# A change to a kernel

A Trainium2 kernel in raw Bass. Each change is traced through the code before it is run; then its result is given, and at the end why.

## The inputs

From the reference program:

~~~python
D_MODEL = 1024
BATCH = 1
SEQ = 512
DEPTH = 1
MEM_LEN = 256
EPS = 1e-6
S5_WIDTH = 512
S5_GROUP = 16
S5_GROUPS = S5_WIDTH // S5_GROUP
S5_STATE = 64
SGU_WIDTH = 1024
SGU_HEADS = 8
SGU_HEAD_DIM = SGU_WIDTH // SGU_HEADS
CHUNK = 128
XATTN_HEADS = 4
XATTN_HEAD_DIM = D_MODEL // XATTN_HEADS
D_FF = ((8 * D_MODEL // 3 + 255) // 256) * 256
OFF_U = S5_WIDTH
OFF_V = OFF_U + SGU_WIDTH
OFF_GA = OFF_V + SGU_WIDTH
OFF_GB = OFF_GA + D_MODEL
IN_COLS = OFF_GB + D_MODEL
DEPTH_2 = 2
HEAD_DIM = 64
BLOCK = 128
ROPE_THETA = 10000.0
FOX_HEADS = 8
DSA_HEADS = 8
IDX_HEADS = 4
IDX_DIM = 64
DSA_TOPK_MAX = 256
RET_HEADS = 8
SWA_Q_HEADS = 8
SWA_KV_HEADS = 2
SWA_WINDOW = 128
N_BRANCH = 4
BRANCH_WIDTH = 8 * HEAD_DIM
D_FF_2 = 2816
CONV_WIDTH = 3
N_IN = sum(COL_SIZES)
_drawn_inputs = setup_inputs
def setup_inputs(seed=0):
    out = dict(first_inputs(seed))
    for name, value in second_inputs(seed + 1).items():
        if name != "x":
            out[name + "_2"] = value
    return out
def setup_inputs(seed=0):
    import zlib
    import numpy as np
    out = dict(_drawn_inputs(seed))
    spreads = {}
    factors = {'s5_lam_re': 64.0,
     'sgu_ln_g': 6.073,
     'sgu_ln_b': 6.312,
     'sgu_bias': 3.577,
     'xattn_norm_g': 8.0,
     'mem_norm_g': 6.455,
     'forget_bias_2': 31.544,
     'ret_norm_2': 5.306,
     'attn_sinks_2': 59.47,
     'conv_b_2': 4.88,
     'final_norm_2': 7.737,
     'ffn_norm_g': 6.608,
     'ffn_norm_2': 3.678}
    for name, (base, spread) in spreads.items():
        noise = np.random.default_rng([zlib.crc32(name.encode()), seed]).standard_normal(out[name].shape)
        drawn = base * np.exp(spread * noise) if base else spread * noise
        out[name] = __import__('jax').numpy.asarray(drawn.astype(out[name].dtype))
    for name, factor in factors.items():
        out[name] = (out[name] * factor).astype(out[name].dtype)
    return out
~~~

## The kernel

This version passes the check below. Parts that the changes do not touch are left out, as marked.

~~~python
from contextlib import ExitStack
import numpy as np
import concourse.bass as bass
from concourse import mybir
ALU = mybir.AluOpType
ACT = mybir.ActivationFunctionType
F32 = mybir.dt.float32
F32R = mybir.dt.float32r
AXX = mybir.AxisListType.X
P = 128
T = 512
NB = T // P
# ... lines 13 to 20 left out
HD = 64
# ... lines 22 to 25 left out
GROUPS, STATE, CHAN = 32, 64, 16
# ... lines 27 to 57 left out
PRIMED = 1
class Ring:
    def __init__(self):
        self.slot, self.split, self.before, self.landed, self.units = {}, {}, {}, {}, {}
        self.room, self.split_room = {}, {}
        at = before = 0
# ... lines 64 to 108 left out
PAIRS = 4
ATTEND = [(br, i, b) for br in ("fox", "dsa") for i in range(PAIRS) for b in (3, 1, 2, 0)]
SLIDE = [("swa", i, b) for i in range(PAIRS) for b in (3, 1, 2, 0)]
STEPS = ATTEND + SLIDE
AHEAD = 3
TILE_AT = {3: 0, 1: 1024, 2: 1536, 0: 2304}
def keys_of(s):
    br, _, b = STEPS[s]
# ... lines 117 to 124 left out
OUTS = {"fox": 0, "dsa": PAIRS, "ret": 2 * PAIRS, "swa": 3 * PAIRS}
ALL_OUTS = 4 * PAIRS
class Weave:
    def __init__(self, names, first, steps, taken):
        self.units = [(name, u) for name, n in names for u in range(n)]
        self.first, self.its = first, list(range(-AHEAD, steps + 1))
# ... lines 131 to 133 left out
    def begun(self, it):
        return sum(self.taken[x] for x in self.its if x < it)
    def at(self, it):
        return self.units[self.begun(it):self.begun(it) + self.taken[it]]
    def has(self, it):
        return 0 <= it < self.steps
WEAVE_A = Weave([("bqC", 8), ("bkC", 8), ("bvC", 8), ("bqD", 8), ("bgC", 8)], 0, len(ATTEND),
                lambda it: 2 if it <= 2 else 1 if it < len(ATTEND) - 1 else 0)
# ... lines 142 to 147 stand in the diff
    def __init__(self):
        self.half, self.before = {}, {}
        last, count = 1, [0, 0]
        for stage, l, jobs in [("a", 0, JOBS_FIRST)] + [("b", l, JOBS_LAYER + JOBS_DOWN[l]) for l in range(LAYERS)]:
# ... lines 152 to 160 left out
    def nth(self, name, l=0, i=0):
# ... lines 162 to 212 left out
def two_blocks(nc, I, out):
    ring, jobs = Ring(), Jobs()
    ds = bass.ds
    with ExitStack() as ctx:
# ... lines 217 to 222 left out
        S = Signals()
        landed = [S[f"weights_landed{s}"] for s in range(SLOTS)]
        weights_high, weights_split = S["weights_high"], S["weights_split"]
# ... lines 226 to 240 left out
        C, at = {}, 0
# ... lines 242 to 249 left out
        qz = sb("qz", 2, T)
# ... lines 251 to 253 left out
        def A(at, *shape, of=arena):
            n = int(np.prod(shape))
            v = of[:, at:at + n]
            if len(shape) == 2:
                v = v.rearrange("p (a b) -> p a b", b=shape[1])
            elif len(shape) == 3:
                v = v.rearrange("p (a b c) -> p a b c", b=shape[1], c=shape[2])
            return v
        def banks(h, n=4, w=T):
            return ps[h][:, 0:n * T].rearrange("p (a b) -> p a b", b=T)[:, :, 0:w]
        def R(at, *shape):
            return A(at, *shape, of=arena_split)
        def plainly(v):
            return v.bitcast(F32)
# ... lines 268 to 281 left out
        masks, same = s5k[:, 264:392].rearrange("p (d k) -> p d k", d=2), s5k[:, 392:408]
# ... lines 283 to 296 left out
        zuH, zuL = R(18432, KD, T), R(10240, KD, T)
        gates_a = {"ga0": A(4096, 4, T), "gb0": A(6144, 4, T), "ga1": A(8192, 4, T), "gb1": A(6144, 4, T)}
        merged_a = A(14336, KD, T)
        merged_aH, merged_aL = [R(4096, 4, T), R(0, 4, T)], R(14336, KD, T)
        mH, mL = R(22528, KD, M), R(8192, KD, M)
        xq, xk, xv = A(10240, KD, T), A(2048, KD, M), A(4096, 2, D)
        xp, xpT, xoH, xoL = A(14336, 2, NB, M), A(16384, 2, 2, T), R(18432, KD, T), R(22528, KD, T)
        taps_kept = nc.dram_tensor("taps_kept", (QUARTERS, P, 15 * CHAN), F32, kind="Internal").ap()
# ... lines 305 to 311 left out
        rms_first = A(17920, T)
        x_scaled, x_squares = A(0, NB, D), A(10240, NB, D)
        token_rms = stat[:, 112:116]
        ffH, ffL = R(0, NF, T), R(11264, NF, T)
        sg_a, ff_raw = A(22528, 2, 2, T), A(24576, 2, 2, T)
# ... lines 317 to 323 stand in the diff
        yCH, yCL, yDH, yDL = R(19456, NB, T), R(21504, NB, T), R(4096, NB, T), R(23552, NB, T)
        fx, fe, fF = A(13568, T), A(14080, T), A(14592, T)
        forget_kept = nc.dram_tensor("forget_kept", (LAYERS, H, T), F32, kind="Internal").ap()
        relu, score = A(19456, NB, T), [None, A(16128, 256), A(16384, 384), A(16768, 512)]
        ret_probs, decay, gsq = A(13312, 2, 2, 1280), A(23552, 4, T), A(19456, NB, T)
        gate_b, merged_b = [A(17408, 4, T), A(8192, 4, T), A(11264, 4, T)], A(13312, KD, T)
        merged_bH, merged_bL = [R(11264, 4, T), R(0, 4, T)], R(13312, KD, T)
        out_high, out_rest = {"fox": yAH, "dsa": yBH, "swa": yDH}, {"fox": yAL, "dsa": yBL, "swa": yDL}
        def logits(s, p):
            n = keys_of(s)[1]
            return A(13312 + TILE_AT[STEPS[s][2]] + p * n, n) if s < len(ATTEND) else A(13312 + s % 4 * 512 + p * 256, n)
# ... lines 335 to 339 left out
        S_AT, T_AT, O_AT = (0, T), 2 * T, 3 * T
        conv = A(22528, 2, 4, T)
        o_out = A(0, NB, D)
        ftm = sb("ftm", NB, H)
# ... lines 344 to 350 stand in the diff
            eng.wait_ge(weights_used, ring.at(ring.before, name, ring.units[name] - 1, l, i) + 1)
        def bank_free(name, j, l=0):
            if j == 3:
                return drained[jobs.half[name]], jobs.nth(name, l)
            first = (3 * len(BY_BANK_A) + 3 * len(BY_BANK_B) * l + 3 * BY_BANK_B.index(name)) if name in BY_BANK_B else \
                3 * BY_BANK_A.index(name)
            return S["bank_read"], first + j + 1
# ... lines 358 to 361 left out
        def read_out(eng, name, l=0, i=0):
            eng.wait_ge(drained[jobs.half[name]], jobs.nth(name, l, i) + 1)
        def lin(w, r0, c0):
            return lambda u: [(slice(0, 512), w[ds(r0 + u * P, P), ds(c0, 512)])]
        block = ctx.enter_context(nc.Block())
        @block.sync
        def _(sp):
            rows = I["x"].rearrange("(b p) d -> p b d", p=P)
            sp.dma_start(vrow[V_MIX:V_MIX + KD, 0, :], I["mix_norm_g"].rearrange("(r p) -> r p", p=P)).then_inc(S["mix_gain_loaded"], 16)
            for b in range(NB):
                sp.dma_start(x_in[:, b, :], rows[:, b, :]).then_inc(S[f"x_loaded{b}"], 16)
# ... lines 373 to 391 left out
            for n in range(2):
                to = bnat[n].rearrange("p (e j) c -> p e j c", j=4)
                for g in range(2):
                    for j in range(4):
                        sp.dma_start(to[STATE * g:STATE * g + STATE, :, j, :], b_rows[n][g][j]).then_inc(S["s5_b_loaded"], 16)
            woven_cols = {"azv0": 1536, "azv1": 2048, "azu0": 512, "azu1": 1024, "aga0": 2560, "agb0": 3584}
            def spread_taps(q):
# ... lines 399 to 403 left out
                rows = taps_kept[q].rearrange("(x c) w -> c x w", c=CHAN)
                for s in range(CHUNK):
                    sp.dma_start(taps_in[q % 2][CHAN * s:CHAN * s + CHAN, :, :],
                                 rows[:, :, (7 - s) * CHAN:(15 - s) * CHAN]).then_inc(S["s5_taps_spread"], 16)
# ... lines 408 to 434 left out
            def layer_vecs(l):
                if l:
                    sp.wait_ge(S["merged_b"], PRIMED + l * 6)
# ... lines 438 to 450 left out
            for l in range(LAYERS):
# ... lines 452 to 462 left out
                def partners(name, buf, n):
                    read_out(sp, name, l)
                    sp.wait_ge(S["roped"], PRIMED + l * 5 + n)
                    for r in range(0, P, 32):
                        sp.dma_start(part[r:r + 32, :, :], buf[r ^ 32:(r ^ 32) + 32, :, :]).then_inc(S["partners"], 16)
                roped = {"qB": ("bmix1", mix1, 0), "kA": ("bqB", qB, 1), "vC": ("bqC", qC, 2), "qD": ("bkC", kC, 3)}
# ... lines 469 to 516 left out
            rows = out.rearrange("(b p) d -> p b d", p=P)
            for g, b in ((0, 0), (0, 1), (1, 0), (0, 2), (1, 1), (0, 3), (1, 2), (1, 3)):
                sp.wait_ge(S[("first_rows_ready", "rows_ready")[g]], b + 1)
                sp.dma_start(rows[:, b, 512 * g:512 * g + 512], o_out[:, b, 512 * g:512 * g + 512]).then_inc(S["stored"], 16)
            sp.wait_ge(S["stored"], 16 * 2 * NB)
        @block.tensor
        def _(pe):
# ... lines 524 to 528 left out
            def unit(o, name, k, act, l=0, i=0, n=T, tokens=None, cols=512, ready=None, chunked=False, into=None, part=range(4)):
# ... lines 530 to 534 left out
                high, rest = act(k)
                for j in range(tokens) if tokens else part:
# ... lines 537 to 539 left out
                    if chunked:
                        dst = o[:, j * T:j * T + T]
                        of = [v.rearrange("p (m a) -> p a m", a=4)[:, j] for v in (high, rest)]
# ... lines 543 to 618 left out
            for n, at in enumerate((10, 1, 2, 3)):
                for g in range(2):
                    rows = slice(32 * g, 32 * g + 32)
# ... lines 622 to 785 left out
            def projected(units):
                for k in units:
                    if k == 0:
                        fill("axo0")
                    unit(ps[1], "axo0", k, split(xoH, xoL), ready=lambda k: (drained[0], jobs.nth(f"axv{k // 2}") + 1))
# ... lines 791 to 825 left out
            for l in range(LAYERS):
# ... lines 827 to 859 left out
                o = fill("bft", l)
                pe.wait_ge(S["forget_sum"], l + 1)
                for b in range(NB):
                    mm = pe.transpose(o[:, b * H:b * H + H], fF[0:H, b * P:b * P + P], ident[0:H, 0:H])
# ... lines 864 to 875 stand in the diff
                        mix2[:, j, MVD + i // 2 * HD:MVD + i // 2 * HD + HD]
                def scores(s):
                    br, i, b = STEPS[s]
                    k0, n = keys_of(s)
                    if s == 0:
# ... lines 881 to 886 stand in the diff
                    mm.then_inc(S["heads_scores"], 1)
                def turn(s, second):
                    if second and turns_of(s) == 1:
                        return
                    n = keys_of(s)[1]
                    first = turns_before(s) + second
                    if not second:
                        pe.wait_ge(S["heads_normed"], nth + s + 1)
                    if first:
                        pe.wait_ge(S["heads_turned_read"], l * TURNS + first)
                    at = T_AT
                    for p in ((0, 1) if turns_of(s) == 1 else (int(second),)):
                        for k in range(0, n, P):
                            mm = pe.transpose(half[:, at:at + P], logits(s, p)[:, k:k + P], ident)
                            at += P
                    mm.then_inc(S["heads_turned"], 1)
                def values(s):
                    br, i, b = STEPS[s]
                    k0, n = keys_of(s)
                    pe.wait_ge(S["heads_turned_read"], l * TURNS + turns_before(s + 1))
                    if s % 4 == 0:
                        pe.wait_ge(S["heads_out_read"], PRIMED + l * ALL_OUTS + OUTS[br] + i)
# ... lines 909 to 933 left out
                for it in WEAVE_A.its:
                    if it + AHEAD == PAIRS * NB:
                        pe.wait_ge(S["roped"], PRIMED + l * 5 + 2)
# ... lines 937 to 939 left out
                def ret_scores(i, banks_of=(0, 1, 2)):
                    for m in banks_of:
# ... lines 942 to 946 left out
                        for j, n, at, _ in bank:
                            for p in range(2):
                                rows = slice(HD * p, HD * p + HD)
# ... lines 950 to 952 left out
                def ret_out(i):
# ... lines 954 to 956 left out
                    else:
                        pe.wait_ge(S["heads_out_read"], PRIMED + l * ALL_OUTS + OUTS["ret"] + max(i - 1, 1))
# ... lines 959 to 966 left out
                pe.wait_ge(S["roped"], PRIMED + l * 5 + 4)
                pe.wait_ge(S["heads_scores_read"], nth + len(ATTEND))
# ... lines 969 to 983 left out
                pe.wait_ge(S["roped"], PRIMED + l * 5 + 5)
                pe.wait_ge(S["heads_out_read"], PRIMED + l * ALL_OUTS + OUTS["ret"] + 3)
# ... lines 986 to 989 left out
                pe.wait_ge(S["heads_out_read"], PRIMED + l * ALL_OUTS + ALL_OUTS)
# ... lines 991 to 1044 left out
        def _(act):
# ... lines 1046 to 1049 left out
            def round_units(name, l, i, units, cols):
                for u in units:
# ... lines 1052 to 1056 left out
                    act.activation(wH[:, p, 0:cols], slot[:, s, 0:cols], ACT.Copy).then_inc(weights_high, 1)
# ... lines 1058 to 1068 left out
            def early_high(name, gains, k, l=0):
                act.activation(nH[:, k, :], hT[:, k, :], ACT.Copy, scale=gains[:, k:k + 1]).then_inc(S["early_high"], 1)
# ... lines 1071 to 1083 left out
            def round_normed(name, k, l=0, first=None):
                act.wait_ge(S["normed_chunk"], split_chunks(name, l) + k + 1)
                if first:
                    act.wait_ge(weights_used, ring.at(ring.before, first, k, l, 0) + 1)
                act.activation(nH[:, k, :], staged(name, k), ACT.Copy).then_inc(S["normed_high"], 1)
# ... lines 1089 to 1097 left out
            R = [row[0:64, n, :] for n in range(20)]
# ... lines 1099 to 1246 left out
            act.activation(yH, y, ACT.Copy).then_inc(S["ya_high"], 1)
# ... lines 1248 to 1272 left out
            act.activation(mH, mT, ACT.Copy).then_inc(S["mem_high"], 1)
            def round_merged(c, ready, merged, high, signal):
                act.wait_ge(*ready)
                act.activation(high[c], merged[:, 4 * c:4 * c + 4, :], ACT.Copy).then_inc(signal, 1)
# ... lines 1277 to 1320 left out
            def x_exp(h):
                act.wait_ge(S["x_max"], h + 1)
                p, half = h % 2, jobs.half[f"axs{h}"]
                for b in range(NB):
                    at = p * 2 * T + b * M
                    ins = act.activation(xp[:, p, b, :], ps[half][:, at:at + M], ACT.Exp, scale=float((D // 4) ** -0.5),
                                         bias=stat[:, 64 + 4 * p + b:65 + 4 * p + b], accum_out=stat[:, 72 + 4 * p + b:73 + 4 * p + b])
# ... lines 1328 to 1331 left out
            def x_outs(h):
                act.wait_ge(S["x_out"], h + 1)
                act.activation(xoH[:, 2 * h:2 * h + 2, :], pair_banks(h), ACT.Copy).then_inc(S["xo_high"], 1)
# ... lines 1335 to 1343 left out
            act.activation(xq[:, 4:6, :], banks(1)[:, 0:2, :], ACT.Copy).then_inc(S["xq_read"], 1)
# ... lines 1345 to 1365 left out
            def round_ff(raw, g):
                act.activation(ffH[:, ds(g * 2, 2), :], raw, ACT.Copy).then_inc(S["ff_high"], 1)
# ... lines 1368 to 1400 left out
            for l in range(LAYERS):
                ahead("bmix1", l)
                if l == 0:
# ... lines 1404 to 1413 left out
                    act.activation(rms[:, :], ps[h][:, T:2 * T], ACT.Sqrt, bias=eps_square, scale=1.0 / D).then_inc(S["token_root"], 1)
# ... lines 1415 to 1424 left out
                act.wait_ge(S["roped"], PRIMED + l * 5 + 1)
                for r in (0, HD):
                    ins = act.activation(kII[r:r + HD, :], mix1[HD:P, 2, :], ACT.Copy)
                ins.then_inc(S["kk_copied"], 1)
                def index_relu(b):
                    act.wait_ge(S["index_dots"], l * 3 + b)
                    act.wait_ge(S["index_scored"], PRIMED + l * 3 + b - 1)
# ... lines 1432 to 1438 left out
                index_relu(3)
                round_units("bqA", l, 0, [2], 512)
                act.wait_ge(S["forget_turned"], l * 2 + 1)
                h = jobs.half["blf"]
# ... lines 1443 to 1449 stand in the diff
                ins.then_inc(S["kk_copied"], 1)
                done(act, "bqB", l)
                evac(qB, banks(jobs.half["bqB"]), jobs.half["bqB"], scale=HD ** -0.5)
                others("bqA", l)
# ... lines 1454 to 1457 left out
                act.activation(fe[0:H, :], fe[0:H, :], ACT.Ln, bias=ones[0:H, 0:1]).then_inc(S["forget_log"], 1)
                ahead("bkA", l)
                done(act, "bqA", l)
                evac(Q, banks(jobs.half["bqA"]), jobs.half["bqA"], scale=HD ** -0.5)
# ... lines 1462 to 1464 left out
                evac(K, banks(jobs.half["bkA"]), jobs.half["bkA"])
# ... lines 1466 to 1475 left out
                nth = l * len(STEPS)
                def exps(s):
                    act.wait_ge(S["heads_max"], nth + s + 1)
# ... lines 1479 to 1484 left out
                def turned(s, second):
# ... lines 1486 to 1488 left out
                    act.wait_ge(S["heads_turned"], l * TURNS + turns_before(s) + second + 1)
                    if s >= 4 and not second:
                        act.wait_ge(S["heads_out"], nth + s - 3)
                    wide_n = 2 * n if turns_of(s) == 1 else n
                    to = n if second else 0
                    act.activation(probs_turned(s)[:, to:to + wide_n], half[:, T_AT:T_AT + wide_n], ACT.Copy)\
                        .then_inc(S["heads_turned_read"], 1)
                def out_high_part(s):
                    br, i, _ = STEPS[s]
                    act.wait_ge(S["heads_out"], nth + s + 1)
                    act.activation(out_high[br][:, i, :], half[:, O_AT:O_AT + T], ACT.Copy).then_inc(S["heads_high"], 1)
                def woven(weave, it, then, ended):
                    first = 4 if it == -AHEAD else min(weave.begun(it - 1) + 4, len(weave.units) + len(then))
# ... lines 1502 to 1505 left out
                    s = weave.first + it
# ... lines 1507 to 1521 left out
                        out_high_part(s - 1)
                    if weave.has(it + AHEAD - 1):
                        exps(s + AHEAD - 1)
                def mixer_read(name):
# ... lines 1526 to 1531 stand in the diff
                        evac_by_bank(kC, h, scale=HD ** -0.5)
                    elif name == "bvC":
                        act.wait_ge(S["fox_biased"], l * 16 + 16)
                        evac_by_bank(vC, h)
                    elif name == "bqD":
                        act.wait_ge(S["heads_out"], nth + 16)
                        evac_by_bank(qD, h, scale=HD ** -0.5)
                    else:
                        act.wait_ge(S["heads_scores_read"], nth + len(ATTEND))
                        evac_by_bank(gC, h)
                def decays(i):
                    for p in range(2):
# ... lines 1544 to 1552 stand in the diff
                    elif it == len(ATTEND) - 1:
                        decays(1)
                for i in range(PAIRS):
                    act.wait_ge(S["ret_out"], l * PAIRS + i + 1)
                    act.activation(otm[:, i, :], ps[i % 2][:, O_AT:O_AT + T], ACT.Copy).then_inc(S["heads_out_read"], 1)
                    if i + 2 < PAIRS:
                        decays(i + 2)
                    if i == 1:
                        read_out(act, "bgC", l)
                        act.activation(gC, gC, ACT.Silu).then_inc(S["gc_ready"], 1)
# ... lines 1563 to 1583 left out
                for it in WEAVE_S.its:
                    woven(WEAVE_S, it, then, gate_read)
                    if it == -AHEAD:
                        act.wait_ge(S["group_var"], l + 1)
                        act.activation(stat[:, 0:32], stat[:, 32:64], ACT.Sqrt, bias=eps, scale=1.0 / HD).then_inc(S["group_std"], 1)
                    if it == TURN_C + 1:
                        act.wait_ge(S["yc_ready"], l + 1)
                        act.activation(yCH, gC, ACT.Copy).then_inc(S["yc_high"], 1)
# ... lines 1592 to 1671 left out
        def _(dve):
            link = Chain(dve, S["dve_step"])
            dve.sem_inc(S["topk_step"], 3)
            for name in ("heads_out_read", "roped", "index_scored", "merged_b"):
                dve.sem_inc(S[name], PRIMED)
# ... lines 1677 to 1683 left out
            def split_norm(name, gains, l=0, ks=range(KD), between=None, at=1):
                first = split_chunks(name, l)
                def whole_chunk(k):
                    if k >= 3:
                        dve.wait_ge(S["normed_split"], first + k - 2)
# ... lines 1689 to 1692 left out
                for k in ks:
                    dve.wait_ge(S["normed_high"], first + k + 1)
                    dve.tensor_tensor(nL[:, k, :], staged(name, k), plainly(nH[:, k, :]), ALU.subtract).then_inc(S["normed_split"], 1)
# ... lines 1696 to 1699 left out
            def early_rest(name, gains, k, l=0):
                dve.wait_ge(S["early_high"], early_chunks(name, l) + k + 1)
                dve.scalar_tensor_tensor(out=nL[:, k, :], in0=hT[:, k, :], scalar=gains[:, k:k + 1], in1=plainly(nH[:, k, :]),
                                         op0=ALU.mult, op1=ALU.subtract).then_inc(S["early_split"], 1)
            def rest(part, whole_value, high):
                return dve.tensor_tensor(part, whole_value, plainly(high), ALU.subtract)
            def add_into(sem, n, to, other):
                dve.tensor_tensor(to, to, other, ALU.add).then_inc(sem, 1)
# ... lines 1708 to 1751 left out
            R = [row[0:64, n, :] for n in range(20)]
# ... lines 1753 to 1823 left out
            for n in range(2):
                ins = dve.tensor_tensor(lam[n], lam[n], lam_size, ALU.mult)
# ... lines 1826 to 1854 left out
            def inputs_matrix(q):
# ... lines 1856 to 1862 left out
                first = mark(dve.tensor_tensor(t[0], l_im, b_im, ALU.mult))
                dve.tensor_tensor(v[1], l_re, b_im, ALU.mult)
                second = mark(dve.tensor_tensor(t[1], l_im, b_re, ALU.mult))
# ... lines 1866 to 1870 left out
            def outputs_matrix(q):
# ... lines 1872 to 1878 left out
                first = mark(dve.tensor_tensor(t[0], l_im, c_im, ALU.mult))
                dve.tensor_tensor(w[1], l_im, c_re, ALU.mult)
                second = mark(dve.tensor_tensor(t[1], l_re, c_im, ALU.mult))
# ... lines 1882 to 1898 left out
            def scan(q):
# ... lines 1900 to 1904 left out
                first = mark(dve.tensor_tensor(pr[1], im, rot_sin, ALU.mult))
                dve.tensor_tensor(pr[2], im, rot_cos, ALU.mult)
                second = mark(dve.tensor_tensor(pr[3], re, rot_sin, ALU.mult))
# ... lines 1908 to 1926 left out
                whole = mark(ins)
# ... lines 1928 to 1930 left out
                first = mark(dve.tensor_tensor(pr[2], pr[3], rot_sin, ALU.mult))
# ... lines 1932 to 1934 left out
                second = mark(dve.tensor_tensor(pr[3], pr[3], rot_cos, ALU.mult))
                if q:
                    dve.wait_ge(S["s5_out"], q)
                for n, (a, b, op, ready) in enumerate(((pr[0], pr[2], ALU.subtract, first), (pr[3], pr[1], ALU.add, second))):
# ... lines 1939 to 1941 left out
                    ins = dve.tensor_tensor(xs[:, 1, n, :, 0:CHUNKS - 1], a[:, 1, :, 1:CHUNKS], b[:, 1, :, 1:CHUNKS], op)
# ... lines 1943 to 1980 left out
            rest(yL[:, 0:3, :], y[:, 0:3, :], yH[:, 0:3, :]).then_inc(S["ya_split"], 1)
# ... lines 1982 to 1988 left out
            rest(yL[:, 3, :], y[:, 3, :], yH[:, 3, :]).then_inc(S["ya_split"], 1)
# ... lines 1990 to 1995 left out
            rest(yL, y, yH).then_inc(S["ya_split"], 1)
# ... lines 1997 to 1999 left out
            for g in range(2):
                dve.wait_ge(S["sv_done"], g + 1)
                half = jobs.half[f"asv{g}"]
                for h in range(4):
                    ins = dve.tensor_tensor(svt[:, h, :].rearrange("p (b t) -> p b t", t=P),
# ... lines 2005 to 2009 left out
            for g in range(2):
                half = slice(4 * g, 4 * g + 4)
                link(dve.tensor_copy(zuH[:, half, :], zu[:, half, :]))
                rest(zuL[:, half, :], zu[:, half, :], zuH[:, half, :]).then_inc(S["yb_split"], 1)
# ... lines 2014 to 2024 left out
            for c in range(2):
                sums = merged_a[:, 4 * c:4 * c + 4, :]
                if c:
                    inverse_root("ass_mem", n=M)
                    for k in range(KD):
                        ins = dve.scalar_tensor_tensor(out=mT[:, k, :], in0=mT[:, k, :], scalar=vec0[:, V_MEM + k:V_MEM + k + 1],
# ... lines 2031 to 2033 left out
                    rest(mL, mT, mH).then_inc(S["mem_split"], 1)
# ... lines 2035 to 2043 left out
            rest(merged_aL[:, 4:8, :], merged_a[:, 4:8, :], merged_aH[1]).then_inc(S["merged_split1"], 1)
# ... lines 2045 to 2064 left out
            def x_rest(h):
                dve.wait_ge(S["xo_high"], h + 1)
                half, two = jobs.half[f"axv{h}"], slice(2 * h, 2 * h + 2)
                rest(xoL[:, two, :], pair_banks(h), xoH[:, two, :]).then_inc(drained[half], 1)
# ... lines 2069 to 2092 left out
            def ff_rest(raw, g, n):
                dve.wait_ge(S["ff_high"], n + 1)
                rest(ffL[:, ds(g * 2, 2), :], raw, ffH[:, ds(g * 2, 2), :]).then_inc(S["ff_split"], 1)
# ... lines 2096 to 2114 left out
            for l in range(LAYERS):
                def scaled_mix():
                    done(dve, "bmix1", l)
                    h = jobs.half["bmix1"]
                    dve.tensor_tensor(mix1, banks(h), all_rms(NB), ALU.mult).then_inc(drained[h], 1)
# ... lines 2120 to 2126 left out
                def rope(name, buf, n, ops=(0, 1, 2)):
# ... lines 2128 to 2134 left out
                    if 2 in ops:
                        dve.tensor_tensor(buf, buf, part, ALU.add).then_inc(S["roped"], 1)
# ... lines 2137 to 2143 left out
                for b in range(1, NB):
# ... lines 2145 to 2150 left out
                    dve.tensor_tensor(score[b], score[b], C["cmask"][:, T - n:T], ALU.add).then_inc(S["index_scored"], 1)
                dve.wait_ge(S["index_scored"], PRIMED + l * 3 + 3)
                def take_best(first, rounds):
                    plain(dve)
                    with dve.Fori(0, rounds) as r:
                        before = l * (6 * TOPK // 8) + first * 6 + r * 6
# ... lines 2157 to 2165 left out
                take_best(0, TOPK // 16)
                dve.wait_ge(S["forget_log"], l + 1)
                steps = link
                steps(dve.tensor_scalar(fx[0:H, :], fx[0:H, :], 0.0, None, ALU.min))
# ... lines 2170 to 2179 stand in the diff
                link(ins)
                if l == 0:
                    read_out(dve, "bss_at")
                    link(dve.reciprocal(rms_first, rms_first))
                    dve.wait_ge(S["normed_split"], split_chunks("bss_at") + KD)
                    for k in range(KD):
                        ins = dve.scalar_tensor_tensor(out=hT[:, k, :], in0=hT[:, k, :], scalar=vec0[:, V_FIN + k:V_FIN + k + 1],
# ... lines 2187 to 2189 left out
                nth = l * len(STEPS)
                def biased(s):
                    br, i, b = STEPS[s]
# ... lines 2193 to 2195 left out
                    for p in range(2):
                        h = 2 * i + p
                        ins = dve.scalar_tensor_tensor(out=logits(s, p), in0=C["cmask"][:, T - n:T], scalar=ftm[:, b, h:h + 1],
                                                       in1=fb[:, h, 0:n], op0=ALU.add, op1=ALU.subtract)
                    ins.then_inc(S["fox_biased"], 1)
                def inverse(s):
                    total = step_stat(72, s)
                    dve.wait_ge(S["heads_probs"], nth + s + 1)
                    if STEPS[s][0] == "swa":
                        link(dve.tensor_tensor(total, total, step_stat(88, s), ALU.add))
                    dve.reciprocal(step_stat(80, s), total).then_inc(S["heads_inverse"], 1)
                def maxima(s):
                    br, i, b = STEPS[s]
                    n = keys_of(s)[1]
                    if br == "fox":
                        dve.wait_ge(S["fox_biased"], l * 16 + s + 1)
                    elif s >= 4:
                        dve.wait_ge(S["heads_turned"], l * TURNS + turns_before(s - 3))
# ... lines 2214 to 2221 stand in the diff
                def normed(s):
                    dve.wait_ge(S["heads_inverse"], nth + s + 1)
                    inv = step_stat(80, s)
                    for p in range(2):
                        ins = dve.tensor_scalar(logits(s, p), logits(s, p), inv[:, p:p + 1], None, ALU.mult)
                    ins.then_inc(S["heads_normed"], 1)
                def negated(s):
                    br, i, _ = STEPS[s]
                    dve.wait_ge(S["heads_scores_read"], nth + s + 1)
                    mx = step_stat(64, s)
                    if br == "swa":
# ... lines 2233 to 2237 left out
                def out_rest_part(s):
                    br, i, _ = STEPS[s]
                    dve.wait_ge(S["heads_high"], l * 12 + s // 4 + 1)
                    rest(out_rest[br][:, i, :], half[:, O_AT:O_AT + T], out_high[br][:, i, :]).then_inc(S["heads_out_read"], 1)
# ... lines 2242 to 2258 left out
                dve.wait_ge(S["forget_rows"], 16 * PAIRS * (l + 1))
                pieces = {0: ("bqB", qB, 1, [0]), 1: ("bqB", qB, 1, [1]), 3: ("bqB", qB, 1, [2]),
                          7: ("bqC", qC, 2, [1]), 9: ("bqC", qC, 2, [2]),
                          13: ("bkC", kC, 3, [0]), 15: ("bkC", kC, 3, [1]), 17: ("bkC", kC, 3, [2]),
                          26: ("bqD", qD, 4, [0]), 27: ("bqD", qD, 4, [1]), 28: ("bqD", qD, 4, [2])}
                def weigh_retained(i):
                    dve.wait_ge(S["ret_decay"], l * PAIRS + i + 1)
                    if i >= 2:
                        dve.wait_ge(S["ret_out"], l * PAIRS + i - 1)
                    for m, bank in enumerate(forward):
                        dve.wait_ge(S["ret_scores"], l * 12 + 3 * i + m + 1)
                        for j, n, at, to in bank:
                            for p in range(2):
                                ins = dve.tensor_tensor(ret_probs[:, i % 2, p, to:to + n], ps[p][:, at:at + n],
                                                        decay[:, i % 2 * 2 + p, 0:n], ALU.mult)
                        ins.then_inc(S["ret_scores_read"], 1)
                for it in WEAVE_A.its:
                    if it == len(ATTEND):
                        weigh_retained(0)
# ... lines 2278 to 2283 stand in the diff
                mean, var = stat[:, 0:32], stat[:, 32:64]
                steps = link
                dve.wait_ge(S["heads_out_read"], PRIMED + l * ALL_OUTS + OUTS["swa"])
                steps(dve.tensor_reduce(mean, grouped, AXX, ALU.add))
                steps(dve.tensor_scalar(mean, mean, 1.0 / HD, None, ALU.mult))
                dve.tensor_tensor(grouped, grouped, wide(mean, HD), ALU.subtract).then_inc(S["group_centred"], 1)
                for it in WEAVE_S.its:
                    woven(WEAVE_S, it)
                    if it == -AHEAD:
                        dve.wait_ge(S["group_squared"], l + 1)
                        dve.tensor_reduce(var, gsq.rearrange("p i (g d) -> p (i g) d", d=HD), AXX, ALU.add).then_inc(S["group_var"], 1)
                    if it == -AHEAD + 2:
                        dve.wait_ge(S["group_std"], l + 1)
                        steps(dve.reciprocal(mean, mean))
                        dve.tensor_tensor(grouped, grouped, wide(mean, HD), ALU.mult).then_inc(S["group_normed"], 1)
                    if it == TURN_C:
# ... lines 2300 to 2302 left out
                        for c in range(NB):
                            ins = dve.scalar_tensor_tensor(out=gC[:, c, :], in0=ps[h][:, c * T:c * T + T],
# ... lines 2305 to 2311 left out
                    if it == TURN_C + 2:
                        dve.wait_ge(S["yc_high"], l + 1)
                        rest(yCL, gC, yCH).then_inc(S["yc_split"], 1)
                gate_of = 0
                for c in range(2):
                    for n in range(4):
# ... lines 2318 to 2328 left out
                        if n:
                            dve.tensor_tensor(sums, sums, gate, ALU.add).then_inc(S["merged_b"], 1)
                            dve.wait_ge(S["merged_b"], PRIMED + l * 6 + c * 3 + n)
                        dve.sem_inc(drained[h], 1)
                dve.wait_ge(S["merged_b_high"], l * 2 + 2)
                rest(merged_bL[:, 4:8, :], merged_b[:, 4:8, :], merged_bH[1]).then_inc(S["merged_split1"], 1)
# ... lines 2335 to 2346 left out
                def conv_group(g):
# ... lines 2348 to 2350 left out
                    for shift, at in ((1, W_C1), (2, W_C0)):
                        for j in range(4):
                            ch = g * 2 + (j if j < 2 else NF + j - 2)
                            ins = dve.scalar_tensor_tensor(out=conv[:, p, j, shift:T], in0=src[:, j * T:j * T + T - shift],
# ... lines 2355 to 2393 left out
        def _(pool):
            def rests(name, l=0, i=0, cols=512, units=None):
                for u in units or range(ring.units[name]):
                    s, p = ring.slot[(name, u)], ring.split[(name, u)]
                    pool.wait_ge(weights_high, ring.at(ring.before, name, u, l, i) + 1)
                    pool.tensor_tensor(wL[:, p, 0:cols], slot[:, s, 0:cols], plainly(wH[:, p, 0:cols]), ALU.subtract)\
                        .then_inc(weights_split, 1)
# ... lines 2401 to 2412 left out
            pool.memset(qz[:, :, :], 0.0).then_inc(S["s5_zeros_set"], 1)
# ... lines 2414 to 2424 left out
            rests("azv0", units=range(3, KD))
            for name in ("azv1", "azu0", "azu1", "aga0", "agb0", "aglu"):
                rests(name)
            pool.wait_ge(S["ws_turned"], 1)
            rows = I["mem"].rearrange("(b p) d -> p b d", p=P)
            for b in range(2):
                pool.dma_start(mem_in[b], rows[:, b, :]).then_inc(S["mem_loaded"], 16)
            for name in ("aga1", "apa0", "apa1"):
                rests(name)
            pool.dma_start(consts[:, 2 * P:], I["consts"][:, 2 * P:N_CONSTS]).then_inc(S["tables_loaded"], 16)
            for name in ("apb0", "agb1", "apb1"):
                rests(name)
            pool.wait_ge(S["merged_a_high"], 1)
            pool.tensor_tensor(merged_aL[:, 0:4, :], merged_a[:, 0:4, :], plainly(merged_aH[0]), ALU.subtract)\
                .then_inc(S["merged_split0"], 1)
            for name in ("wo", "wk", "wv", "wq", "xo"):
                for g in range(2):
                    rests(f"a{name}{g}")
            for name in [f"aup{g}" for g in range(NG)] + ["adn0", "adn1"]:
                rests(name)
            for l in range(LAYERS):
                rests("bmix1", l)
                rests("bmix2", l, cols=MIX2)
                for name in ("qB", "qA", "kA", "vA", "qC", "kC", "vC", "qD", "gC"):
                    rests("b" + name, l)
                for name in ("gt0a", "gt1a", "gt2a", "br0a", "br1a", "br2a", "gt3a", "br3a"):
                    rests("b" + name, l)
                for n in range(4):
                    rests(f"bgt{n}b", l)
                    rests(f"bbr{n}b", l)
                pool.wait_ge(S["merged_b_high"], l * 2 + 1)
                pool.tensor_tensor(merged_bL[:, 0:4, :], merged_b[:, 0:4, :], plainly(merged_bH[0]), ALU.subtract)\
                    .then_inc(S["merged_split0"], 1)
                rests("bwo0", l)
                rests("bwo1", l)
                for name in [f"bup{g}" for g in range(NG)] + ["bdn0", "bdn1"]:
                    rests(name, l)
# ... lines 2462 to 2488 left out
~~~

## The check

Each version is built for the chip and then run in the instruction-level simulator with its race detector on. The run must end, and the outputs must be finite and agree with the reference within bounds. A version can fail by a data race, a semaphore race, a deadlock, NaN or inf, wrong values, a read of memory that it has not written, or a refusal by the build. The simulator fills memory that was never written with NaN and refuses most reads of bytes that still belong to an earlier tile.

## Change 1, to the kernel above

~~~diff
--- before.py
+++ after.py
@@ -142,6 +142,7 @@
 WEAVE_S = Weave([("bgt0a", 8), ("bgt1a", 8), ("bgt2a", 8), ("bbr0a", 4)], len(ATTEND), len(SLIDE),
                 lambda it: 0 if it == 2 else 1 if it in (-1, 1) or 7 <= it < 15 else 2)
 TURN_C = 1
+STACK_AT = (9, 11, 17, 21)
 BY_BANK_A = ["azv1", "azu0", "azu1", "aga0", "agb0", "aglu"]
 BY_BANK_B = ["bkC", "bvC", "bqD", "bgC", "bret", "btC", "bgt1a", "bgt2a", "bbr0a"]
 class Jobs:
@@ -317,7 +318,8 @@
         Q, K, V, qB = A(0, NB, T), A(2048, NB, T), A(4096, NB, T), A(6144, NB, T)
         mix1, mix2 = A(8192, NB, T), A(10240, NB, MIX2)
         qC, kC, vC, qD, gC = A(8192, NB, T), A(19456, NB, T), A(21504, NB, T), A(4096, NB, T), A(11264, NB, T)
-        kBB, kII, kDD, selb = A(11264, T), A(17408, T), qz, A(11776, 1280)
+        kBH, kBL, kII, kDD, selb = R(11056, T), R(11568, T), A(17408, T), qz, A(12080, 1152)
+        stack = [R(18432, 2, T), R(26624, 2, T)]
         fb, part = A(19456, H, T), A(23552, NB, T)
         otm = A(8192, PAIRS, T)
         yAH, yAL, yBH, yBL = R(0, NB, T), R(2048, NB, T), R(6144, NB, T), R(25600, NB, T)
@@ -344,7 +346,8 @@
         sink = sb("sink", H)
         both = sb("both", KD)
         fbias = sb("fbias", 1)
-        SEL_AT = (0, 128, 384, 768)
+        SEL_AT = (None, 0, 256, 640)
+        STACKED = 1 + PAIRS
         forward = [[(0, 512, 0, 0)], [(1, 384, 512, 512), (3, 128, 896, 896)], [(2, 256, 1024, 1024)]]
         ret_at = {j: to for bank in forward for j, _, _, to in bank}
         def done(eng, name, l=0, i=0):
@@ -864,12 +867,11 @@
                 mm.then_inc(S["forget_turned"], 1)
                 some("bvA", [5, 6, 7], tokens=NB)
                 half = ps[1]
-                queries = {"fox": Q, "dsa": qB, "swa": qD}
+                queries = {"fox": Q, "swa": qD}
                 nth = l * len(STEPS)
                 def keys_at(br, i, p, k0, n):
                     rows = slice(HD * p, HD * p + HD)
-                    return K[rows, i, k0:k0 + n] if br == "fox" else kBB[rows, k0:k0 + n] if br == "dsa" else \
-                        kDD[rows, i // 2, k0:k0 + n]
+                    return K[rows, i, k0:k0 + n] if br == "fox" else kDD[rows, i // 2, k0:k0 + n]
                 def values_at(br, i, p, j):
                     at = (2 * i + p) * HD
                     return V[:, j, at:at + HD] if br == "fox" else mix2[:, j, MVB:MVB + HD] if br == "dsa" else \
@@ -881,6 +883,14 @@
                         pe.wait_ge(drained[1], jobs.nth("bbr1a", l))
                     elif s != len(ATTEND):
                         pe.wait_ge(S["heads_scores_read"], nth + s)
+                    if br == "dsa":
+                        pe.wait_ge(S["stack_rest"], l * STACKED + 1 + i + 1)
+                        for p in range(2):
+                            for m, keys in enumerate((kBH, kBL)):
+                                mm = pe.matmul(half[:, S_AT[p]:S_AT[p] + n], stack[i % 2][:, p, b * P:b * P + P], keys[:, 0:n],
+                                               start=(m == 0), stop=(m == 1))
+                        mm.then_inc(S["heads_scores"], 1)
+                        return
                     for p in range(2):
                         mm = pe.matmul(half[:, S_AT[p]:S_AT[p] + n], queries[br][HD * p:HD * p + HD, i, b * P:b * P + P],
                                        keys_at(br, i, p, k0, n), start=True, stop=True)
@@ -1443,7 +1453,8 @@
                 evac(fx[0:H, :], ps[h][0:H, 0:T], h, ACT.Identity, bias=fbias[0:H, :])
                 round_units("bqA", l, 0, [3], 512)
                 for r in (0, HD):
-                    act.activation(kBB[r:r + HD, :], mix1[0:HD, 2, :], ACT.Copy)
+                    ins = act.activation(kBH[r:r + HD, :], mix1[0:HD, 2, :], ACT.Copy)
+                ins.then_inc(S["stack_high"], 1)
                 for g in range(2):
                     for r in (0, HD):
                         ins = act.activation(kDD[r:r + HD, g, :], mix1[HD * g:HD * g + HD, 3, :], ACT.Copy)
@@ -1526,6 +1537,7 @@
                     done(act, name, l)
                     h = jobs.half[name]
                     if name == "bqC":
+                        act.wait_ge(S["stack_rest"], l * STACKED + 1)
                         evac_by_bank(qC, h)
                     elif name == "bkC":
                         act.wait_ge(S["fox_biased"], l * 16 + 8)
@@ -1544,9 +1556,20 @@
                         ins = act.activation(decay[:, i % 2 * 2 + p, :], C["dist"], ACT.Exp,
                                              scale=C["logdecay"][:, 2 * i + p:2 * i + p + 1])
                     ins.then_inc(S["ret_decay"], 1)
+                def stack_high(i):
+                    if i == 0:
+                        act.wait_ge(S["roped"], PRIMED + l * 5 + 2)
+                    if i >= 2:
+                        act.wait_ge(S["heads_scores"], nth + 4 * PAIRS + 4 * (i - 1))
+                    for p in range(2):
+                        rows = slice(HD * p, HD * p + HD)
+                        ins = act.activation(stack[i % 2][rows, p, :], qB[rows, i, :], ACT.Copy)
+                    ins.then_inc(S["stack_high"], 1)
                 after = [("bgt0a", u) for u in range(4)]
                 for it in WEAVE_A.its:
                     woven(WEAVE_A, it, after, mixer_read)
+                    if it in STACK_AT:
+                        stack_high(STACK_AT.index(it))
                     if it == len(ATTEND) - 2:
                         act.wait_ge(S["roped"], PRIMED + l * 5 + 5)
                         decays(0)
@@ -2170,10 +2193,16 @@
                 steps(dve.tensor_tensor(fx[0:H, :], fx[0:H, :], fe[0:H, :], ALU.subtract))
                 dve.tensor_tensor_scan(fF[0:H, :], ones[0:H, 0:1].to_broadcast([H, T]), fx[0:H, :], 0.0, ALU.mult, ALU.add)\
                    .then_inc(S["forget_sum"], 1)
+                def stack_rest(n, to, whole, high):
+                    dve.wait_ge(S["stack_high"], l * STACKED + n + 1)
+                    for at, value, part_of in zip(to, whole, high):
+                        ins = rest(at, value, part_of)
+                    ins.then_inc(S["stack_rest"], 1)
+                first, second = slice(0, HD), slice(HD, P)
+                stack_rest(0, (kBL[first, :], kBL[second, :]), [mix1[first, 2, :]] * 2, [kBH[first, :]] * 2)
                 take_best(TOPK // 16, TOPK // 16)
                 dve.wait_ge(S["topk_step"], (l + 1) * (6 * TOPK // 8) + 3)
                 dve.wait_ge(S["kk_copied"], l * 2 + 2)
-                dve.tensor_copy(selb[:, 0:P], C["cmask"][:, T - P:T])
                 for b in range(1, NB):
                     at = SEL_AT[b]
                     ins = dve.tensor_scalar(selb[:, at:at + (b + 1) * P], score[b], GONE, NEG, ALU.not_equal, ALU.mult)
@@ -2214,8 +2243,8 @@
                     dve.wait_ge(S["heads_scores"], nth + s + 1)
                     mx = step_stat(64, s)
                     for p in range(2):
-                        bias = logits(s, p) if br == "fox" else selb[:, SEL_AT[b]:SEL_AT[b] + n] if br == "dsa" else \
-                            C["band"][:, 2 * P - n:2 * P]
+                        bias = logits(s, p) if br == "fox" else C["band"][:, 2 * P - n:2 * P] if br == "swa" else \
+                            selb[:, SEL_AT[b]:SEL_AT[b] + n] if b else C["cmask"][:, T - P:T]
                         ins = dve.tensor_tensor_reduce(logits(s, p), half[:, S_AT[p]:S_AT[p] + n], bias, 1.0, -3e38,
                                                        ALU.add, ALU.max, mx[:, p:p + 1])
                     ins.then_inc(S["heads_scores_read"], 1)
@@ -2278,6 +2307,11 @@
                     woven(WEAVE_A, it, ("bqC", qC, 2, [0]) if it == 6 else None)
                     if it in pieces:
                         rope(*pieces[it])
+                    if it - 1 in STACK_AT:
+                        i = STACK_AT.index(it - 1)
+                        of = stack[i % 2]
+                        stack_rest(1 + i, (of[second, 0, :], of[first, 1, :]), (qB[first, i, :], qB[second, i, :]),
+                                   (of[first, 0, :], of[second, 1, :]))
                 for i in range(1, PAIRS):
                     weigh_retained(i)
                 grouped = otm.rearrange("p i (g d) -> p (i g) d", d=HD)
~~~

### Trace

**Step 1. Inventory, in diff order.**
- Constant `STACK_AT = (9, 11, 17, 21)`.
- Addresses: `kBB` gives way to `kBH` (11056) and `kBL` (11568); `selb` moves to 12080 with 1152 columns; `stack` gets 18432 and 26624.
- `SEL_AT = (None, 0, 256, 640)`, `STACKED = 5`.
- PE: "dsa" leaves `queries` and `keys_at`; a dsa branch in `scores` waits on `stack_rest` and runs two matmuls per head into `half` at 0 and T.
- ACT: the copy to `kBH` increments `stack_high`; `bqC` evacuation waits on `stack_rest`; `stack_high(i)` is new.
- DVE: `stack_rest(n, ...)` is new; the `cmask` copy into `selb` goes; `maxima` chooses its bias anew; four calls follow the ropes.

**Step 2. Do the small buffers fit?** `mix2` starts at 10240 with 4 rows of MIX2. Its contents by the input sizes are one 64-wide value head, two 64-wide value heads, 4 index weights and at most 8 forget columns: at most 204, so 816 columns, ending at 11056. The definition of MIX2 is left out; this count meets `kBH` exactly. `kBH` is 11056..11568, `kBL` 11568..12080, `selb` 12080..13232, and `logits` begin at 13312. For `selb`, b=1 takes 0..256, b=2 256..640, b=3 640..1152. All fit.

**Step 3. Does b=0 lose its mask?** The copied content was `C["cmask"][:, T - P:T]`, and `maxima` now reads that slice directly for dsa with b=0, n=128. The conditional reads fox, then swa, then `selb` if b, else `cmask`. The `None` is never indexed in printed lines.

**Step 4. Is the arithmetic whole?** For head 0, rows 0..63 of `stack[..][:, 0]` hold the high part (ACT) and rows 64..127 the rest (DVE, from `qB[first] - of[first, 0]`). For head 1, the halves swap. `kBH` and `kBL` hold the same key in both halves. Summed over 128 rows and m=0,1: (qH+qL)·kH + (qH+qL)·kL, the full product. Both halves of all operands are written. `start=(m == 0)` opens each group; head 0 and head 1 use different banks, n ≤ 512. Dropping `k0` needs k0=0 for dsa: `SEL_AT` spans (b+1)*P keys, and n=512 at b=3 leaves no other start.

**Step 5. Operand legality.** The DVE subtraction for head 0 reads both inputs from partition 0 and writes from 64; for head 1 both start at 64. The Trainium skill's VectorE page warns of two SBUF inputs in different quadrants; here both match. The `kBL` inputs both start at 0. The new matmul operands are split-typed views written by ACT and DVE through those same views, as `nH` and `nL` are.

**Step 6. Counts.** Per layer `stack_high` gets 1 + 4, `stack_rest` 1 + 4, matching 5. Layer 0: `stack_rest(0)` waits 1; `stack_rest(1+i)` waits i+2; PE waits i+2. Layer 1: first wait 6, pair 3 waits 10, and ten is the total. `kk_copied` keeps both increments.

**Step 7. Can the new waits lock?** Scores run at it+3, shown by `if it + AHEAD == PAIRS * NB` before the wait for roped qB.
- i=0: ACT at 9 waits `roped` +2, given by DVE at it=3. DVE rest at 10; PE needs it at 13.
- i=1: ACT 11, DVE 12, PE 17.
- i=2: ACT at 17 waits `heads_scores` 20, meaning step 19, PE at 16. DVE 18, PE needs it at 21.
- i=3: ACT at 21 waits 24, step 23, PE at 20. DVE 22, PE 25.

Every wait looks back. ACT's kBH copy precedes `forget_log`, which DVE awaits before `stack_rest(0)`.

**Step 8. Are the sources still alive?** `qC` overlays `mix1`; its evacuation now waits `l * STACKED + 1`, after DVE's read. `yBH` overlays `qB` with the same pair index; ACT writes it after `heads_out` of pair i, which follows scores of pair i, which waited for that pair's rest. `gC` (11264..13312) waits `heads_scores_read` 32, hence after the last read of `kBH`, `kBL` and `selb`.

**Step 9. Is 18432..19456 free for stack[0]?** `logits` end at 15872; `ret_probs` end at 18432; `rms_first` ends at 18432; `fb` begins at 19456. `gate_b[0]` (17408..19456) reads a job finished in the slide phase, after step 27's scores on PE. The address of `probs_turned` is left out; four tiles of 2560 columns after 15872 would end at exactly 18432. Reuse: `stack_high(2)` waits for pair 0's four scores, and DVE follows ACT through `stack_high`.

**Step 10. Is 26624..27648 free for stack[1]?** `conv` ends at 26624, `part` at 25600. But `yBL` is 25600..27648, so `yBL[:, 2, :]` is exactly `stack[1][:, 0, :]`, and `yBL[:, 3, :]` is head 1's half. Pair 3 uses stack[1]. DVE writes `yBL[:, 2, :]` in `out_rest_part(27)`; PE reads stack[1] in scores 28..31. Steps 28..30 are issued at it 25..27. Scores 31, at it=28, is the close one.

**Step 11. What orders step 31's read before that write?** `out_rest_part(27)` waits `heads_high`, which waits `heads_out` for step 27. That alone covers scores 31 only if PE issues them before values(27). Otherwise DVE's own `maxima(31)`, with `dve.wait_ge(S["heads_scores"], nth + s + 1)`, must come first in its iteration 28. ACT's printed `out_high_part(s - 1)` places the output work at it=28, the iteration in which maxima(31) is due. The bodies of PE's and DVE's `woven` are left out, so neither order is visible; a maxima-first order on DVE closes it. `yBL[:, 3, :]` is written after values(31), so after scores 31.

**Step 12. Names.** `first`, `second`, `i`, `of` are rebound in the DVE layer loop; printed nested functions bind their own `first` and `i`. Two more semaphores are taken; their total is not printed.

**Step 13. Weighing.** Counts, values, waits and the small addresses agree. The riskiest access is `yBL` pair 2 over `stack[1]`; the line likely to close it is the `heads_scores` wait in `maxima(31)`, whose place is unseen. If that placement fails and PE does not issue scores 31 before values(27), a data race would be met. No printed line shows a fault, so the version is expected to pass.

Verdict before the run: it passes the check (chance of passing: 75 in 100).

### Result

The version passed the check. It also gave the right result on a Trainium2 chip.

## Why change 1 passed

A near version failed with a data race:

~~~text
RaceCondition: Serialization hazard (Pool instruction with Q7 core 4 writing SBUF partitions 64-79 then Pool instruction with Q7 core 0 writing SBUF partitions 64-79): the earlier instruction is Pool instruction #369 and engine Pool is only synchronized with Pool instructions through #365 when the current instruction issues; two Q7 cores both reading, or both writing, the same 16 SBUF partitions at the same time can corrupt data and hang the Pool engine (seen on trn2 hardware). Make the Pool engine wait for the earlier instruction's completion before it issues the current one.
Earlier instruction:
[cut]
~~~

From that version to this one:

~~~diff
--- before.py
+++ after.py
@@ -2194,4 +2194,11 @@
                 dve.tensor_tensor_scan(fF[0:H, :], ones[0:H, 0:1].to_broadcast([H, T]), fx[0:H, :], 0.0, ALU.mult, ALU.add)\
                    .then_inc(S["forget_sum"], 1)
+                def stack_rest(n, to, whole, high):
+                    dve.wait_ge(S["stack_high"], l * STACKED + n + 1)
+                    for at, value, part_of in zip(to, whole, high):
+                        ins = rest(at, value, part_of)
+                    ins.then_inc(S["stack_rest"], 1)
+                first, second = slice(0, HD), slice(HD, P)
+                stack_rest(0, (kBL[first, :], kBL[second, :]), [mix1[first, 2, :]] * 2, [kBH[first, :]] * 2)
                 take_best(TOPK // 16, TOPK // 16)
                 dve.wait_ge(S["topk_step"], (l + 1) * (6 * TOPK // 8) + 3)
@@ -2301,4 +2308,9 @@
                     if it in pieces:
                         rope(*pieces[it])
+                    if it - 1 in STACK_AT:
+                        i = STACK_AT.index(it - 1)
+                        of = stack[i % 2]
+                        stack_rest(1 + i, (of[second, 0, :], of[first, 1, :]), (qB[first, i, :], qB[second, i, :]),
+                                   (of[first, 0, :], of[second, 1, :]))
                 for i in range(1, PAIRS):
                     weigh_retained(i)
@@ -2468,22 +2480,6 @@
                 rests("bmix1", l)
                 rests("bmix2", l, cols=MIX2)
-                def stack_rest(n, to, whole, high):
-                    pool.wait_ge(S["stack_high"], l * STACKED + n + 1)
-                    for at, value, part_of in zip(to, whole, high):
-                        ins = pool.tensor_tensor(at, value, plainly(part_of), ALU.subtract)
-                    ins.then_inc(S["stack_rest"], 1)
-                first, second = slice(0, HD), slice(HD, P)
-                for name in ("qB", "qA"):
+                for name in ("qB", "qA", "kA", "vA", "qC", "kC", "vC", "qD", "gC"):
                     rests("b" + name, l)
-                stack_rest(0, (kBL[first, :], kBL[second, :]), [mix1[first, 2, :]] * 2, [kBH[first, :]] * 2)
-                for name in ("kA", "vA"):
-                    rests("b" + name, l)
-                for n, (name, u) in enumerate(WEAVE_A.units):
-                    for i, it in enumerate(STACK_AT):
-                        if n == WEAVE_A.begun(it) + 4:
-                            of = stack[i % 2]
-                            stack_rest(1 + i, (of[second, 0, :], of[first, 1, :]), (qB[first, i, :], qB[second, i, :]),
-                                       (of[first, 0, :], of[second, 1, :]))
-                    rests(name, l, units=[u])
                 for name in ("gt0a", "gt1a", "gt2a", "br0a", "br1a", "br2a", "gt3a", "br3a"):
                     rests("b" + name, l)
~~~

The half-and-rest stack could most easily have broken in the cross-partition writes, such as `kBL[second, :]` filled from `mix1[first, 2, :]`. Here `stack_rest` runs on VectorE: `dve.wait_ge(S["stack_high"], ...)`, then `rest(...)`, which is `dve.tensor_tensor`. No Q7 cores share that work.

The near version issued the same subtractions with `pool.tensor_tensor`. By the settled rule, a Pool instruction's cores are counted from its operand's start partition. With `second = slice(HD, P)` as output, core 0 writes partitions 64-79. In a full-width Pool instruction such as a `rests` subtraction, core 4 writes those partitions. The message names exactly this order, core 4 then core 0, with Pool synchronized only through #365 while the earlier instruction is #369. The printed part of the message does not name the source lines; likely the pair is a `rests` write into `wL`, then the write to `kBL[second, :]` or to `of[second, 0, :]`. Different bytes do not help, since the message's rule is about the same 16 partitions. The near version's `pool.wait_ge(S["stack_high"], ...)` waits for ScalarE's copies, not for Pool's earlier instruction.

The printed Pool subtractions that remain name no start partition other than 0, so they keep one core map.

The trace in hindsight. The forecast was right. Steps 4 to 8 carried it: full product, input quadrants equal, counts of five per layer, waits that look back, sources still alive. Recounted: 10240 + 4 × 204 = 11056; `selb` ends at 13232; stack[1] and `yBL` meet at 26624. Step 2's MIX2, step 9's `probs_turned` and step 11's order inside `woven` rested on left-out lines. The pass settles these for the simulator: no race was found there, including `yBL[:, 2, :]` over stack[1]. It does not show which line orders step 11. Step 5 noted that head 0 writes from partition 64, but did not record that the choice of VectorE is what makes such a shifted write safe from the Q7 core hazard.

To carry over. When an elementwise instruction writes from a start partition other than 0, check its engine: on Pool the Q7 cores are counted from that start, so it needs a wait or an explicit drain that covers the completion of earlier Pool work that wrote the same 16 partitions through another core.
